# Adaptive-norm transformer block: gated FFNs around GLA and HGRN mixers

A Trainium2 kernel in raw Bass, and a series of changes to it. Each change is traced through the code, then its result is given.

The kernel runs a gated FFN over two token groups, then two GLA head pairs and four HGRN heads as a mixer, then a second gated FFN over the last 512 tokens. Weights stream through two slots: the sync queue loads `w_raw`, the scalar queue makes `w_hi`, the Vector queue makes `w_lo`, and each product is three matmuls over these halves. Modulation blocks are loaded by the Pool queue, multiplied into the small `ada_ps` in `psX` bank 2 before the first FFN and between its pairs, and evacuated by `ada_out`. The eight `psA` and `psX` banks are reused from stage to stage. Counting semaphores order the engines: `s_loaded`, `s_hi`, `s_lo` and `s_done` for the slots, and one step counter per engine inside the mixer.

## The inputs

The reference program's inputs, by name, type and shape:

~~~text
x: float32 [1, 512, 1024]
c: float32 [1, 1024]
ctx: float32 [1, 256, 1024]
c_ctx: float32 [1024]
w_ada: float32 [1, 1024, 9216]
b_ada: float32 [1, 9216]
ln_gain: float32 [1, 3, 1024]
ln_bias: float32 [1, 3, 1024]
ffn1_w_in: float32 [1, 1024, 5632]
ffn1_w_out: float32 [1, 2816, 1024]
w_mix_in: float32 [1, 1024, 4128]
gla_a2_fwd: float32 [1, 16, 256]
gla_a2_bwd: float32 [1, 16, 256]
gla_a_bias_fwd: float32 [1, 256]
gla_a_bias_bwd: float32 [1, 256]
hgrn_lb_logits: float32 [2, 2, 512]
gla_norm_gain: float32 [1, 128]
hgrn_norm_gain: float32 [1, 128]
w_mix_out: float32 [1, 1024, 1024]
ffn2_w_in: float32 [1, 1024, 5632]
ffn2_w_out: float32 [1, 2816, 1024]
~~~

## The kernel

This version passes the check below. Parts that the changes do not touch are left out, as marked.

~~~python
from contextlib import ExitStack
import concourse.bass as bass
from concourse import mybir
F32 = mybir.dt.float32
F32R = mybir.dt.float32r
I32 = mybir.dt.int32
ALU = mybir.AluOpType
ACT = mybir.ActivationFunctionType
P = 128
D = 1024
KT = D // P
FF = 2816
CTX, SEQ = 256, 512
TOK = CTX + SEQ
TC, TL = CTX // P, SEQ // P
TT = TC + TL
CHUNK = 32
NCH = TOK // CHUNK
CPT = P // CHUNK
CC = CTX // CHUNK
LC = SEQ // CHUNK
ALPHA = 2.0 ** 0.25
GLA_PAIRS, HGRN_HEADS = 2, 4
C_GQ, C_GK, C_GV, C_GG, C_LR = 0, 256, 512, 1024, 1536
C_RQ, C_RFF, C_RFB, C_RI, C_RG = 1568, 2080, 2592, 3104, 3616
R_BADA, R_GBIAS, R_LB, R_GAIN, R_C = 0, 72, 76, 92, 94
N_ROWS = 110
SLOT = 8 * 256
# ... lines 29 to 31 left out
ADA_FIRST = 8
ADA_BLOCKS = 36
SEED = 1
class Steps:
    def __init__(self, sem, names_gla, names_hgrn):
        self.sem, self.names = sem, {"G": list(names_gla), "H": list(names_hgrn)}
        self.turn = 0
    def at(self, group, name):
        kind, n = group
        base = 0 if kind == "G" else GLA_PAIRS * len(self.names["G"])
        return base + n * len(self.names[kind]) + (self.names[kind].index(name) + 1)
    def before(self, group):
        kind, n = group
        base = 0 if kind == "G" else GLA_PAIRS * len(self.names["G"])
        return base + n * len(self.names[kind])
    def start(self, group):
        self.kind, self.turn = group[0], 0
    def done(self, ins, name):
        assert self.names[self.kind][self.turn] == name, (self.names[self.kind][self.turn], name)
        self.turn += 1
        ins.then_inc(self.sem, 1)
    def end(self):
        assert self.turn == len(self.names[self.kind])
def heads_of(kind):
    return ((0, 0, 64), (1, 64, 64)) if kind == "G" else ((0, 0, 128),)
def scan_tiles(d):
    return list(range(TT)) if d == 0 else list(range(TC))[::-1] + list(range(TC, TT))[::-1]
# ... lines 59 to 101 left out
def build(nc, t, out):
    with ExitStack() as ctx:
        def sb(name, shape, dt=F32, where=ctx):
            return where.enter_context(nc.sbuf_tensor(name, shape, dt))
        def sem(name):
            return ctx.enter_context(nc.semaphore(name))
# ... lines 108 to 136 left out
        def ffn_set(where, tag, n_hidden, n):
            return (sb(f"hid_hi_{tag}", [P, n_hidden, n], F32R, where),
                    sb(f"hid_lo_{tag}", [P, n_hidden, n], F32R, where),
                    sb(f"yT_{tag}", [P, KT, n], F32, where),
                    sb(f"glu_{tag}", [P, 4, n], F32, where))
# ... lines 142 to 161 left out
        T = [work[:, i * TOK:(i + 1) * TOK] for i in range(5)]
# ... lines 163 to 169 left out
        psA = ctx.enter_context(nc.psum_tensor("psA", [P, 4, 512], F32))
        psX = ctx.enter_context(nc.psum_tensor("psX", [P, 4, 512], F32))
        turn = psX[:, 0:2, :].rearrange("p a b -> p (a b)")
        turn_y = psX[:, 2:4, :].rearrange("p a b -> p (a b)")
        ada_ps = psX[:, 2, 0:4].rearrange("p (a b) -> p a b", b=2)
        def ada_slot(b):
            return ada_slots[0 if b is None else b % 4]
        def xn_of(q):
            glu = ffn1[3] if q < 2 * TT else ffn2[3]
            return xn if q % 2 == 0 else glu[:, :, :].rearrange("p a b -> p (a b)")[:, 0:D]
        s_zero = sem("constants_set")
        s_const = sem("constants_loaded")
        s_x = sem("x_loaded")
        s_loaded = [sem(f"slot{s}_loaded") for s in range(2)]
        s_hi = [sem(f"slot{s}_hi_ready") for s in range(2)]
        s_lo = [sem(f"slot{s}_lo_ready") for s in range(2)]
        s_done = [sem(f"slot{s}_products_done") for s in range(2)]
        s_ada_first = [sem(f"ada_slot{i}_loaded") for i in range(4)]
        s_ada_loaded = sem("ada_loaded")
        s_ada_done = sem("ada_products_done")
        s_ada_out = sem("ada_evacuated")
        s_cols_ps = sem("cols_turned")
        s_cols = sem("cols_ready")
        s_silu_c = sem("silu_c_ready")
        s_lbe = sem("lb_exp_ready")
        s_own = sem("vector_chain")
        s_scale = sem("scale_ready")
        s_stat = sem("stats_ready")
        s_std = sem("std_ready")
        s_xn = sem("xn_ready")
# ... lines 200 to 230 left out
                mix_out_pair = pair + 2 * (GLA_PAIRS + HGRN_HEADS)
                pair = mix_out_pair + 2
                continue
            first, ph = 0, []
            for n in parts:
                ph.append((n, first, pair, pair + n // 2, n_in, n_out))
                pair += n // 2 + 4
                n_in += n // 2
                n_out += 4
                first += n
            ffn_phases[name] = ph
        last_pair = pair - 1
        ada_plan, ada_after, block_at = {}, [], ADA_FIRST
        for name in "AB":
            for n, _, p_in, p_out, _, _ in ffn_phases[name]:
                for start, count in ((p_in, n // 2), (p_out, 4)):
                    if block_at + count > ADA_BLOCKS:
                        continue
                    extra = (ADA_BLOCKS - ADA_FIRST) - 25 > len(ada_plan)
                    ada_plan[start] = (block_at - start, block_at + count if extra else None)
                    block_at += count + extra
            ada_after.append(block_at)
        assert block_at == ADA_BLOCKS
        y0_before, y1_before, y0_after, y1_after, y0_wait, y1_wait = {}, {}, {}, {}, {}, {}
        n0 = n_1 = 0
        for name in ("A", "B", "F"):
            ph = ffn_phases[name]
            for j, (_, _, p_in, p_out, _, _) in enumerate(ph):
                y0_after[p_in] = y0_after[p_out] = n0
                y1_before[p_in] = y1_before[p_out] = n_1
                y0_wait[p_out] = [max(n0 - 2 + 2 * u, 0) if j == 0 else n0 for u in range(2)]
                y1_wait[p_out] = [max(n_1 - 2 + 2 * u, 0) if j else n_1 for u in range(2)]
                y0_wait[p_out][0] = max(n0 - 2, 0)
                y1_wait[p_out][0] = max(n_1 - 2, 0)
# ... lines 265 to 279 left out
        def slot_view(buf, k, c):
            return buf[:, 0:k * c].rearrange("p (k c) -> p k c", c=c)
        def halves(k):
            return (0, (k + 1) // 2), ((k + 1) // 2, k)
        def mix_group_pair(g):
            return mix_pair + 2 * g[1] + (2 * GLA_PAIRS if g[0] == "H" else 0)
        block = ctx.enter_context(nc.Block())
        @block.sync
        def _(sp):
            def slot_free(s, p):
                sp.wait_ge(s_lo[s], p + SEED)
            def ffn_loads(phases, wi, wo):
                for n, first, p_in, p_out, _, _ in phases:
                    with sp.Fori(p_in, p_in + n // 2) as p:
                        for s in range(2):
                            slot_free(s, p)
                            c0 = (first - 2 * p_in) * P + s * FF
                            for a, b in halves(KT):
                                sp.dma_start(slot_view(w_raw[s], KT, 256)[:, a:b, :],
                                             wi[:, a:b, bass.ds(p * 256 + c0, 256)]).then_inc(s_loaded[s], 16)
                    with sp.Fori(p_out, p_out + 4) as p:
                        for s in range(2):
# ... lines 302 to 307 left out
            def gain_bias(s):
                for dst, name in ((gain_b, "ln_gain"), (bias_b, "ln_bias")):
                    sp.dma_start(dst, t[name][s:s + 1, :].broadcast_to([P, D])).then_inc(s_gb, 16)
# ... lines 311 to 318 left out
            sp.dma_start(ident[:, :], t["k_ident"]).then_inc(s_const, 16)
            sp.dma_start(ones[:, :], t["k_ones"]).then_inc(s_const, 16)
            sp.dma_start(cmask[:, :], t["k_cmask"]).then_inc(s_const, 16)
            sp.dma_start(smask[:, :], t["k_smask"]).then_inc(s_const, 16)
# ... lines 323 to 334 left out
            def mix_slot(s, p, *pieces):
                slot_free(s, p)
                if len(pieces) == 2:
                    for i, c0 in enumerate(pieces):
                        sp.dma_start(slot_view(w_raw[s], 2 * KT, P)[:, i * KT:(i + 1) * KT, :],
                                     wmi[:, :, bass.ds(c0, P)]).then_inc(s_loaded[s], 16)
                    return
                (c0, width), = pieces
                for a, b in halves(KT):
                    sp.dma_start(slot_view(w_raw[s], KT, width)[:, a:b, :],
                                 wmi[:, a:b, bass.ds(c0, width)]).then_inc(s_loaded[s], 16)
            for pr in range(GLA_PAIRS):
                p = mix_group_pair(("G", pr))
# ... lines 348 to 361 left out
            for i in range(2):
                p = mix_out_pair + i
                for s in range(2):
                    slot_free(s, p)
                    for a, b in halves(KT):
                        sp.dma_start(slot_view(w_raw[s], KT, 256)[:, a:b, :],
                                     wmo[:, a:b, (2 * i + s) * 256:(2 * i + s + 1) * 256]).then_inc(s_loaded[s], 16)
            sp.wait_ge(dvs.sem, dvs.before(("H", HGRN_HEADS)))
            gain_bias(1)
            ffn_loads(ffn_phases["F"], w2i, w2o)
# ... lines 372 to 375 left out
                sp.dma_start(out[i * P:(i + 1) * P, :], xtok[:, TC + i, :]).then_inc(s_out, 16)
            sp.wait_ge(s_out, 16 * TL)
        @block.gpsimd
        def _(pool):
            nc.gpsimd.memset(attT[:, :, :], 0.0).then_inc(s_zero, 1)
            nc.gpsimd.memset(eps_ln[:, :], 1e-5).then_inc(s_zero, 1)
            nc.gpsimd.memset(eps_rms[:, :], 1e-6).then_inc(s_zero, 1)
            def ada(b):
                if not isinstance(b, int):
                    pool.wait_ge(s_ada_done, b)
                elif b >= 4:
                    pool.wait_ge(s_ada_done, b if b >= ADA_FIRST else b - 3)
                first = isinstance(b, int) and b < ADA_FIRST
                pool.dma_start(ada_slot(b if first else None)[:, :, :], wad[:, :, bass.ds(b * 256, 256)]
                               ).then_inc(s_ada_first[b % 4] if first else s_ada_loaded, 16)
            for b in range(ADA_FIRST):
                ada(b)
            for name in "AB":
                for n, _, p_in, p_out, _, _ in ffn_phases[name]:
                    for start, count in ((p_in, n // 2), (p_out, 4)):
                        if start in ada_plan:
                            off, extra = ada_plan[start]
                            with pool.Fori(start + off, start + off + count) as b:
                                ada(b)
                            if extra is not None:
                                ada(extra)
            pool.wait_ge(s_xn, 2 * TT)
            nc.gpsimd.memset(ctx_part[0:32, TOK:TOK + 512], 0.0).then_inc(s_a2z, 1)
            pool.wait_ge(s_a2z, 1)
            pool.dma_start(a2[0][0:16, :], t["gla_a2_fwd"]).then_inc(s_a2, 16)
            pool.dma_start(a2[1][16:32, :], t["gla_a2_bwd"]).then_inc(s_a2, 16)
        @block.scalar
        def _(act):
            def split_hi(s, p):
                act.wait_ge(s_loaded[s], p * 32 + 32)
                act.wait_ge(s_lo[s], p + SEED)
                act.wait_ge(s_done[s], p)
                nc.scalar.activation(w_hi[s][:, :], w_raw[s][:, :], ACT.Copy).then_inc(s_hi[s], 1)
            n_stat = [0]
            def std_of():
                n_stat[0] += 1
                act.wait_ge(s_stat, n_stat[0])
                nc.scalar.activation(std[:, :], mv[:, 1:2], ACT.Sqrt, bias=eps_ln[:, :]).then_inc(s_std, 1)
# ... lines 419 to 432 left out
            def norms(posts, pres):
                for i in range(max(len(posts), len(pres))):
                    if posts:
                        std_of()
                    if posts and pres and i:
                        modulate(pres[i - 1])
                    if pres:
                        std_of()
                    if not posts and i:
                        modulate(pres[i - 1])
                if pres:
                    modulate(pres[-1])
            def ffn(phases, bufs, n, gate_count, gated, segs):
                hid_hi, _, yT, glu = bufs
                sg, hf = glu[:, 0:2, :], glu[:, 2:4, :]
                for j, (tiles, _, p_in, p_out, i0, _) in enumerate(phases):
                    with act.Fori(0, tiles // 2) as i:
                        p = i + p_in
                        act.wait_ge(s_done[0], p + 1)
                        split_hi(0, p + 1)
                        act.wait_ge(s_hf, i * 2 + 2 * i0 + SEED)
                        for u in range(2):
                            nc.scalar.activation(sg[:, u, :], psA[:, u, 0:n], ACT.Silu).then_inc(s_silu, 1)
                        act.wait_ge(s_done[1], p + 1)
                        split_hi(1, p + 1)
                        for u in range(2):
                            act.wait_ge(s_hf, i * 2 + (2 * i0 + u + 1) + SEED)
                            nc.scalar.activation(hid_hi[:, bass.ds(i * 2 + u, 1), :], hf[:, u:u + 1, :],
                                                 ACT.Copy).then_inc(s_hidhi, 1)
                    def out_pair(p, u, d):
                        act.wait_ge(s_done[0], p + 1)
                        split_hi(0, p + 1)
                        act.wait_ge(s_done[1], p + 1)
                        if j == 0:
                            for v in range(2):
                                nc.scalar.activation(yT[:, bass.ds(d + v, 1), :], psA[:, 2 * u + v:2 * u + v + 1, 0:n],
                                                     ACT.Copy).then_inc(s_y0, 1)
                    last = p_out + 3 == last_pair
                    if not last:
                        with act.Fori(0, 2) as hh:
                            for u in range(2):
                                p = hh * 2 + (p_out + u)
                                out_pair(p, u, hh * 4 + 2 * u)
                                split_hi(1, p + 1)
                    else:
                        for o in range(3):
                            out_pair(p_out + o, o % 2, 2 * o)
                            split_hi(1, p_out + o + 1)
                act.wait_ge(s_scale, gate_count)
                act.wait_ge(s_y1, y1_after[phases[0][2]] + SEED)
                for k in range(KT):
                    for v, a, b in segs:
                        ins = nc.scalar.activation(yT[:, k, a:b], yT[:, k, a:b], ACT.Copy,
                                                   scale=gate_w[:, k, v:v + 1])
                ins.then_inc(s_ygate, 1)
# ... lines 488 to 501 left out
            def mixer(g):
                kind, _ = g
                acs.start(g)
                p = mix_group_pair(g)
                prev = lambda: (act.wait_ge(dvs.sem, dvs.before(g)), act.wait_ge(pes.sem, pes.before(g)))
                def wait_self(name):
                    act.wait_ge(acs.sem, acs.at(g, name))
                def wait_dve(name):
                    act.wait_ge(dvs.sem, dvs.at(g, name))
                def wait_pe(name):
                    act.wait_ge(pes.sem, pes.at(g, name))
                def gating(d, s):
                    lat = slice(TC * P, TOK)
# ... lines 515 to 524 left out
                if kind == "G":
                    pr = g[1]
                    act.wait_ge(s_done[0], p + 1)
                    split_hi(0, p + 1)
                    acs.done(nc.scalar.activation(T[1][:, 0:2 * n1].rearrange("p (a b) -> p a b", b=n1),
                                                  psA[:, 0:2, 0:n1], ACT.Copy), "k")
                    act.wait_ge(s_done[1], p + 1)
                    acs.done(nc.scalar.activation(qf[:, :], psA[:, 2, :], ACT.Copy, scale=64.0 ** -0.5), "q")
                    if pr == 0:
# ... lines 534 to 555 left out
                else:
                    act.wait_ge(s_done[0], p + 1)
                    split_hi(0, p + 1)
                    acs.done(nc.scalar.activation(T[0].rearrange("p (a b) -> p a b", b=n1),
                                                  psA[:, 0:2, 0:n1], ACT.Sigmoid), "sig0")
                    act.wait_ge(s_done[1], p + 1)
                    split_hi(1, p + 1)
                    acs.done(nc.scalar.activation(tail[1][:, :].rearrange("p (a b) -> p a b", b=n1),
                                                  psA[:, 2:4, 0:n1], ACT.Sigmoid), "sig1")
                    for d in range(2):
                        wait_dve(f"f{d}")
                        acs.done(nc.scalar.activation(T[3], T[0], ACT.Ln), f"ln{d}")
                        gating(d, 1.0)
                for i, _, _ in heads_of(kind):
                    act.wait_ge(s_done[0], p + 2)
                    src = psX[:, 0:2, 0:n1] if kind == "H" else psA[:, 2 * i:2 * i + 2, 0:n1]
                    if i == 1:
                        wait_pe("vT0")
                    acs.done(nc.scalar.activation(vf.rearrange("p (a b) -> p a b", b=n1), src, ACT.Copy), f"vf{i}")
                    if i == 0:
                        split_hi(0, p + 2)
                        act.wait_ge(s_done[1], p + 2)
                        if kind == "H":
                            acs.done(nc.scalar.activation(qf[:, :], psX[:, 2, :], ACT.Sigmoid), "sigq")
                            acs.done(nc.scalar.activation(gates[0][:, :], psX[:, 3, :], ACT.Sigmoid), "sigg0")
                        split_hi(1, p + 2)
                    wait_pe(f"vT{i}")
                    acs.done(nc.scalar.activation(vtok[i][:, 0:4, :], psX[:, 0, :].rearrange("p (a b) -> p a b", b=P),
                                                  ACT.Copy), f"vt{i}a")
                    acs.done(nc.scalar.activation(vtok[i][:, 4:6, :],
                                                  psX[:, 1, 0:2 * P].rearrange("p (a b) -> p a b", b=P),
                                                  ACT.Copy), f"vt{i}b")
                if kind == "G":
                    for i in range(2):
                        acs.done(nc.scalar.activation(gates[i][:, :], psX[:, 2 + i, :], ACT.Sigmoid), f"sigg{i}")
                for i, _, _ in heads_of(kind):
                    wait_pe(f"o{TL - 1}{i}")
                    if i == 1:
                        wait_pe("ms0")
                    acs.done(nc.scalar.activation(T[0][:, 0:SEQ], psX[:, 2 + i, :], ACT.Square), f"sq{i}")
                    wait_pe(f"ms{i}")
                    if i == 1:
                        wait_dve("on0")
                    acs.done(nc.scalar.activation(T[2][:, 0:SEQ], psA[:, i, :], ACT.Ln, bias=eps_rms[:, :],
                                                  scale=1.0 / P), f"lnms{i}")
                    wait_self(f"lnms{i}")
                    acs.done(nc.scalar.activation(T[3][:, 0:SEQ], T[2][:, 0:SEQ], ACT.Exp, scale=-0.5), f"rinv{i}")
                acs.end()
            for pr in range(GLA_PAIRS):
                mixer(("G", pr))
            with act.Fori(0, HGRN_HEADS) as h:
                mixer(("H", h))
            act.wait_ge(dvs.sem, dvs.before(("H", HGRN_HEADS)))
            for k in range(KT):
                nc.scalar.activation(h_hi[:, k, TC * P:TOK], mT[:, k, :], ACT.Copy).then_inc(s_mhi, 1)
            act.wait_ge(s_m, KT)
            act.wait_ge(s_scale, 4)
            for i in range(2):
                p = mix_out_pair + i
                for s in range(2):
                    act.wait_ge(s_done[s], p + 1)
                    split_hi(s, p + 1)
                    for u in range(2):
# ... lines 619 to 625 left out
        def _(dve):
            own = [0]
            def link(ins):
                own[0] += 1
                ins.then_inc(s_own, 1)
                dve.wait_ge(s_own, own[0])
            def split_lo(s, p):
                dve.wait_ge(s_hi[s], p + 1)
                nc.vector.tensor_tensor(w_lo[s][:, :], w_raw[s][:, :], w_hi[s][:, :].bitcast(F32),
                                        ALU.subtract).then_inc(s_lo[s], 1)
            def ada_out(b):
                dve.wait_ge(s_ada_done, b + 1)
                bias = cols[:, bass.ds(b * 2, 2)].unsqueeze(2).to_broadcast([P, 2, 2])
                nc.vector.tensor_tensor(mods[:, bass.ds(b * 2, 2), :], ada_ps, bias, ALU.add).then_inc(s_ada_out, 1)
            n_stat = [0]
            def normalize(src, dst, done):
# ... lines 642 to 672 left out
            def norms(posts, pres):
                for i in range(max(len(posts), len(pres))):
                    if posts:
                        post(posts[i])
                    if posts and pres and i:
                        low_part(pres[i - 1])
                    if pres:
                        pre(pres[i])
                    if not posts and i:
                        low_part(pres[i - 1])
                if pres:
                    low_part(pres[-1])
            def scale_of(s):
                dve.wait_ge(s_ada_out, min(12 * s + 8, ADA_BLOCKS))
                dve.wait_ge(s_mod, (0, TT, 2 * TT)[s])
                nc.vector.tensor_scalar(scale1[:, :, :], mods[:, 24 * s:24 * s + 8, :], 1.0, None,
                                        ALU.add).then_inc(s_scale, 1)
            def gate_of(s):
                dve.wait_ge(s_ada_out, 12 * s + 12)
                nc.vector.tensor_scalar(gate_w[:, :, :], mods[:, 24 * s + 16:24 * s + 24, :],
                                        1.0 if s == 1 else 0.5, None, ALU.mult).then_inc(s_scale, 1)
            def ffn(phases, bufs, n):
                hid_hi, hid_lo, yT, glu = bufs
                sg, hf = glu[:, 0:2, :], glu[:, 2:4, :]
                for j, (tiles, _, p_in, p_out, i0, _) in enumerate(phases):
                    with dve.Fori(0, tiles // 2) as i:
                        p = i + p_in
                        split_lo(0, p + 1)
                        dve.wait_ge(s_done[1], p + 1)
                        dve.wait_ge(s_hid, i * 2 + 2 * i0 + SEED)
                        for u in range(2):
                            dve.wait_ge(s_silu, i * 2 + (2 * i0 + u + 1) + SEED)
                            nc.vector.tensor_tensor(hf[:, u, :], psA[:, 2 + u, 0:n], sg[:, u, :],
                                                    ALU.mult).then_inc(s_hf, 1)
                        split_lo(1, p + 1)
                        for u in range(2):
                            dve.wait_ge(s_hidhi, i * 2 + (2 * i0 + u + 1))
                            nc.vector.tensor_tensor(hid_lo[:, bass.ds(i * 2 + u, 1), :], hf[:, u:u + 1, :],
                                                    hid_hi[:, bass.ds(i * 2 + u, 1), :].bitcast(F32),
                                                    ALU.subtract).then_inc(s_hid, 1)
                        if p_in in ada_plan:
                            ada_out(p + ada_plan[p_in][0])
                    if p_in in ada_plan and ada_plan[p_in][1] is not None:
                        ada_out(ada_plan[p_in][1])
                    def out_pair(p, u, d):
                        split_lo(0, p + 1)
                        dve.wait_ge(s_done[1], p + 1)
                        if j:
                            for v in range(2):
                                y = yT[:, bass.ds(d + v, 1), :]
                                nc.vector.tensor_tensor(y, psA[:, 2 * u + v:2 * u + v + 1, 0:n], y,
                                                        ALU.add).then_inc(s_y1, 1)
                    if j:
                        dve.wait_ge(s_y0, y0_after[p_out] + SEED)
                        dve.wait_ge(s_y1, y1_before[p_out] + SEED)
                    if p_out + 3 == last_pair:
                        for o in range(3):
                            out_pair(p_out + o, o % 2, 2 * o)
                            split_lo(1, p_out + o + 1)
                        dve.wait_ge(s_done[1], p_out + 4)
                        for v in range(2):
                            y = yT[:, 6 + v:7 + v, :]
                            nc.vector.tensor_tensor(y, psA[:, 2 + v:3 + v, 0:n], y, ALU.add).then_inc(s_y1, 1)
                    else:
                        with dve.Fori(0, 2) as hh:
                            for u in range(2):
                                p = hh * 2 + (p_out + u)
                                out_pair(p, u, hh * 4 + 2 * u)
                                split_lo(1, p + 1)
                                if p_out in ada_plan:
                                    ada_out(p + ada_plan[p_out][0])
                    if p_out in ada_plan and ada_plan[p_out][1] is not None:
                        ada_out(ada_plan[p_out][1])
            for ring in (s_lo[0], s_lo[1], s_hf, s_hid, s_y1):
                dve.sem_inc(ring, SEED)
            dve.wait_ge(s_cols_ps, 1)
            nc.vector.tensor_copy(cols[:, :], psX[:, 3, 0:N_ROWS]).then_inc(s_cols, 1)
            dve.wait_ge(s_cols, 1)
            lg = cols[:, R_LB:R_LB + 16].rearrange("p (d l h) -> p d l h", d=2, l=2)
# ... lines 752 to 779 left out
            def mixer(g):
# ... lines 781 to 783 left out
                def wait_self(name):
                    dve.wait_ge(dvs.sem, dvs.at(g, name))
                def wait_act(name):
                    dve.wait_ge(acs.sem, acs.at(g, name))
                def wait_pe(name):
                    dve.wait_ge(pes.sem, pes.at(g, name))
                dve.wait_ge(dvs.sem, dvs.before(g))
                dve.wait_ge(pes.sem, pes.before(g))
                dve.wait_ge(acs.sem, acs.before(g))
                if kind == "H":
                    nc.vector.tensor_copy(lbh[:, 0, :], lb[:, :, bass.ds(n, 1)].rearrange("p a b -> p (a b)"))
# ... lines 795 to 836 left out
                if kind == "H":
                    wait_act("sigg0")
                    dvs.done(nc.vector.scalar_tensor_tensor(out=qf[:, :], in0=qf[:, :], scalar=128.0 ** -0.5,
                                                            in1=psX[:, 2, :], op0=ALU.mult, op1=ALU.mult), "q")
# ... lines 841 to 926 left out
        def _(pe):
            def product(dst, w_h, w_l, x_h, x_l, start, stop):
                nc.tensor.matmul(dst, w_l, x_h, start=start, stop=False)
                nc.tensor.matmul(dst, w_h, x_l, start=False, stop=False)
                return nc.tensor.matmul(dst, w_h, x_h, start=False, stop=stop)
            def project(s, view, c, width, cells):
                for dst, a, n in cells:
                    for k in range(KT):
                        ins = product(dst, view(w_hi[s])[:, k, c:c + width], view(w_lo[s])[:, k, c:c + width],
                                      h_hi[:, k, a:a + n], h_lo[:, k, a:a + n], k == 0, k == KT - 1)
                return ins
            def ada(b):
                first = isinstance(b, int) and b < ADA_FIRST
                w_a = ada_slot(b if first else None)
                if first:
                    pe.wait_ge(s_ada_first[b % 4], 16 * (b // 4 + 1))
                else:
                    pe.wait_ge(s_ada_loaded, b * 16 - 16 * (ADA_FIRST - 1))
                pe.wait_ge(s_ada_out, b)
                for j in range(2):
                    for k in range(KT):
                        ins = nc.tensor.matmul(ada_ps[:, j, :], w_a[:, k, j * P:(j + 1) * P],
                                               small[:, k:16:KT], start=k == 0, stop=k == KT - 1)
                ins.then_inc(s_ada_done, 1)
            def pre(q):
                pe.wait_ge(s_xn, q + 1)
                pe.wait_ge(s_mod, q)
                for k in range(KT):
                    ins = nc.tensor.transpose(turn[:, k * P:(k + 1) * P], xn_of(q)[:, k * P:(k + 1) * P], ident[:, :])
                ins.then_inc(s_turned, 1)
            def post(q, yT, c0):
# ... lines 958 to 960 left out
                ins.then_inc(s_yturned, 1)
            def norms(posts, pres, yT=None):
                for i in range(len(posts) or len(pres)):
                    if posts and i == 0:
                        post(posts[0], yT, 0)
                    if i + 1 < len(posts):
                        post(posts[i + 1], yT, (i + 1) * P)
                    if pres:
                        pre(pres[i])
            def ffn(phases, bufs, n, c0):
                hid_hi, hid_lo, yT, _ = bufs
                view = lambda w: slot_view(w, KT, 256)
                for j, (tiles, _, p_in, p_out, i0, _) in enumerate(phases):
                    if j:
                        pe.wait_ge(s_y0, y0_after[p_in] + SEED)
                        pe.wait_ge(s_y1, y1_before[p_in] + SEED)
                    with pe.Fori(0, tiles // 2) as i:
                        p = i + p_in
                        for s, free in ((0, s_silu), (1, s_hf)):
                            pe.wait_ge(s_lo[s], p + 1 + SEED)
                            pe.wait_ge(free, i * 2 + 2 * i0 + SEED)
                            for u in range(2):
                                ins = project(s, view, u * P, P, [(psA[:, 2 * s + u, 0:n], c0, n)])
                            ins.then_inc(s_done[s], 1)
                        if p_in in ada_plan:
                            ada(p + ada_plan[p_in][0])
                    if p_in in ada_plan and ada_plan[p_in][1] is not None:
                        ada(ada_plan[p_in][1])
                    pe.wait_ge(s_hid, 2 * i0 + tiles + SEED)
                    def out_pair(p, u):
                        kk = tiles // 2
                        for s in range(2):
                            pe.wait_ge(s_lo[s], p + 1 + SEED)
                            for v in range(2):
                                for k in range(kk):
                                    hk = s * kk + k
                                    c = slice(v * P, (v + 1) * P)
                                    ins = product(psA[:, 2 * u + v, 0:n], slot_view(w_hi[s], kk, 256)[:, k, c],
                                                  slot_view(w_lo[s], kk, 256)[:, k, c], hid_hi[:, hk, :],
                                                  hid_lo[:, hk, :], hk == 0, hk == tiles - 1)
                            ins.then_inc(s_done[s], 1)
                    with pe.Fori(0, 2) as hh:
                        for u in range(2):
                            p = hh * 2 + (p_out + u)
                            if j == 0:
                                pe.wait_ge(s_y0, hh * 4 + y0_wait[p_out][u] + SEED)
                            else:
                                pe.wait_ge(s_y1, hh * 4 + y1_wait[p_out][u] + SEED)
                            out_pair(p, u)
                            if p_out in ada_plan:
                                ada(p + ada_plan[p_out][0])
                    if p_out in ada_plan and ada_plan[p_out][1] is not None:
                        ada(ada_plan[p_out][1])
            pe.wait_ge(s_const, 16 * 13)
            nc.tensor.transpose(psX[:, 3, 0:N_ROWS], rows[0:N_ROWS, :], ident[0:N_ROWS, 0:N_ROWS]).then_inc(s_cols_ps, 1)
            pe.wait_ge(s_silu_c, 1)
            for b in range(ADA_FIRST):
                ada(b)
            norms([], range(TT))
            pe.wait_ge(s_h, TT)
            for g, (t0, nt) in enumerate(FFN1_GROUPS):
                ffn(ffn_phases["AB"[g]], ffn1, n1, t0 * P)
                pe.wait_ge(s_ygate, g + 1)
                pe.wait_ge(s_ada_out, ada_after[g])
                norms(range(t0, t0 + nt), range(TT + t0, TT + t0 + nt), ffn1[2])
            def mixer(g):
                kind, n = g
                pes.start(g)
                p = mix_group_pair(g)
                heads = heads_of(kind)
                def wait_act(name):
                    pe.wait_ge(acs.sem, acs.at(g, name))
                def wait_dve(name):
                    pe.wait_ge(dvs.sem, dvs.at(g, name))
                def all_tokens(bank):
                    return [(psA[:, bank, 0:n1], 0, n1), (psA[:, bank + 1, 0:n1], n1, n1)]
                pe.wait_ge(acs.sem, acs.before(g))
                pe.wait_ge(dvs.sem, dvs.before(g))
                one = lambda w: slot_view(w, KT, P)
                second = lambda w: slot_view(w, 2 * KT, P)[:, KT:2 * KT, :]
                wide = lambda w: slot_view(w, KT, 256)
                x_all = [(psX[:, 0, 0:n1], 0, n1), (psX[:, 1, 0:n1], n1, n1)]
                pe.wait_ge(s_lo[0], p + 1 + SEED)
                if kind == "H":
                    project(0, one, 0, P, all_tokens(0)).then_inc(s_done[0], 1)
                    pe.wait_ge(s_lo[1], p + 1 + SEED)
                    project(1, one, 0, P, all_tokens(2)).then_inc(s_done[1], 1)
                    pe.wait_ge(s_lo[0], p + 2 + SEED)
                    project(0, one, 0, P, x_all).then_inc(s_done[0], 1)
                    pe.wait_ge(s_lo[1], p + 2 + SEED)
                    project(1, one, 0, P, [(psX[:, 2, :], TC * P, SEQ)])
                    project(1, second, 0, P, [(psX[:, 3, :], TC * P, SEQ)]).then_inc(s_done[1], 1)
                else:
                    ins = project(0, one, 0, P, all_tokens(0))
                    if n == 0:
                        ins = project(0, second, 0, P, [(psA[:, 2, :], TC * P, SEQ)])
                    ins.then_inc(s_done[0], 1)
                    pe.wait_ge(s_lo[1], p + 1 + SEED)
                    if n == 0:
                        low = lambda w: slot_view(w, KT, 32)
                        ins = project(1, low, 0, 32, [(psX[0:32, i, 0:n1], i * n1, n1) for i in range(2)])
                    else:
                        ins = project(1, one, 0, P, [(psA[:, 2, :], TC * P, SEQ)])
                    ins.then_inc(s_done[1], 1)
                    pe.wait_ge(s_lr, 1)
                    pe.wait_ge(s_a2, 32)
# ... lines 1067 to 1073 left out
                    for i in range(2):
                        ins = project(0, wide, i * P, P, all_tokens(2 * i))
                    ins.then_inc(s_done[0], 1)
                    wait_act("z1")
                    pe.wait_ge(s_lo[1], p + 2 + SEED)
                    for i in range(2):
                        ins = project(1, wide, i * P, P, [(psX[:, 2 + i, :], TC * P, SEQ)])
                    ins.then_inc(s_done[1], 1)
                for i, _, _ in heads:
                    wait_act(f"vf{i}")
# ... lines 1084 to 1094 left out
                    else:
                        wait_dve(f"kt{m - 2}")
                    tt = scan_tiles(d)[s]
                    pes.done(nc.tensor.transpose(psX[:, d, 0:P], tail[d][:, tt * P:(tt + 1) * P], ident[:, :]),
                             f"T{m}")
                turn_tail(0)
                for m in range(2 * TT):
                    if m + 1 < 2 * TT:
                        turn_tail(m + 1)
                    s, d = m // 2, m % 2
                    tt = scan_tiles(d)[s]
                    wait_dve(f"kt{m}")
                    if s:
                        wait_dve(f"S{d}_{s * CPT - 1}")
                    for c in range(CPT):
                        for i, p0, pn in heads:
                            ins = nc.tensor.matmul(psA[p0:p0 + pn, d, c * P:(c + 1) * P],
                                                   kt4[d][:, c, p0:p0 + pn], vtok[i][:, tt, :],
                                                   start=True, stop=True, skip_group_check=True)
                    pes.done(ins, f"U{m}")
                wait_dve("qdec1")
                for d in range(2):
                    wait_dve(f"S{d}_{NCH - 2}")
                seq = [(a, i) for a in range(TL) for i, _, _ in heads]
                for at, (tt, i) in enumerate(seq):
                    _, p0, pn = heads[i]
                    cols_t = slice(tt * P, (tt + 1) * P)
                    for d in range(2):
                        if at:
# ... lines 1124 to 1131 left out
                        if d == 0:
                            pes.done(ins, f"intra{tt}{i}0")
                    for d in range(2):
                        for c in range(CPT):
                            ch = tt * CPT + c
                            m = ch if d == 0 else LC - 1 - ch
                            cc = slice(ch * CHUNK, (ch + 1) * CHUNK)
                            ins = nc.tensor.matmul(o[:, cc], St[d][p0:p0 + pn, m, :], qdec[d][p0:p0 + pn, cc],
                                                   start=False, stop=True, skip_group_check=True)
                    pes.done(ins, f"o{tt}{i}")
                for i, _, _ in heads:
                    wait_act(f"sq{i}")
                    pes.done(nc.tensor.matmul(psA[:, i, :], ones[:, :], T[0][:, 0:SEQ], start=True, stop=True),
                             f"ms{i}")
                pes.end()
            pe.wait_ge(s_h, 2 * TT)
            for pr in range(GLA_PAIRS):
                mixer(("G", pr))
            with pe.Fori(0, HGRN_HEADS) as h:
                mixer(("H", h))
            pe.wait_ge(s_m, KT)
            pe.wait_ge(acs.sem, acs.before(("H", HGRN_HEADS)))
            for i in range(2):
                for s in range(2):
                    pe.wait_ge(s_lo[s], mix_out_pair + i + 1 + SEED)
                    if i:
                        pe.wait_ge(s_mo, 2 * s + 2)
                    for u in range(2):
                        ins = project(s, lambda w: slot_view(w, KT, 256), u * P, P,
                                      [(psA[:, 2 * s + u, :], TC * P, SEQ)])
                    ins.then_inc(s_done[s], 1)
            pe.wait_ge(s_mo, KT)
            norms(range(TT, TT + TL), range(2 * TT, 2 * TT + TL), mT)
# ... lines 1165 to 1168 left out
def position_rows():
# ... lines 1170 to 1172 left out
    def emb(n):
        a = np.arange(n).astype(np.float32)[:, None] * omega.astype(np.float32)[None, :]
        return np.concatenate([np.sin(a), np.cos(a)], axis=-1).astype(np.float32)
    return emb(SEQ // 64), np.tile(emb(64), (2, 1))
def constants():
# ... lines 1178 to 1182 left out
    return {
# ... lines 1184 to 1186 left out
        "k_smask": np.tile(starts[None, :], (P, 1)).astype(mybir.dt.np(mybir.dt.bfloat16)),
# ... lines 1188 to 1191 left out
def kernel(**inputs):
# ... lines 1193 to 1205 left out
    tensors = {n: nc.dram_tensor(n, a.shape, mybir.dt.from_np(a.dtype), kind="ExternalInput").ap()
               for n, a in arrays.items()}
    out = nc.dram_tensor("out", (SEQ, D), F32, kind="ExternalOutput").ap()
# ... lines 1209 to 1212 left out
~~~

## The check

Each version is built for the chip and then run in the instruction-level simulator with its race detector on. The run must end, and the outputs must be finite and agree with the reference within bounds. A version can fail by a data race (a PSUM bank conflict among them), a semaphore race, a deadlock, NaN or inf, wrong values, a read of memory that it has not written, or a refusal by the build. The simulator fills memory that was never written with NaN and refuses most reads of bytes that still belong to an earlier tile.

## Change 1, to the kernel above

~~~diff
--- before.py
+++ after.py
@@ -184,7 +184,6 @@
         s_hi = [sem(f"slot{s}_hi_ready") for s in range(2)]
         s_lo = [sem(f"slot{s}_lo_ready") for s in range(2)]
         s_done = [sem(f"slot{s}_products_done") for s in range(2)]
-        s_ada_first = [sem(f"ada_slot{i}_loaded") for i in range(4)]
         s_ada_loaded = sem("ada_loaded")
         s_ada_done = sem("ada_products_done")
         s_ada_out = sem("ada_evacuated")
@@ -240,7 +239,7 @@
                 first += n
             ffn_phases[name] = ph
         last_pair = pair - 1
-        ada_plan, ada_after, block_at = {}, [], ADA_FIRST
+        ada_plan, block_at = {}, ADA_FIRST
         for name in "AB":
             for n, _, p_in, p_out, _, _ in ffn_phases[name]:
                 for start, count in ((p_in, n // 2), (p_out, 4)):
@@ -249,7 +248,6 @@
                     extra = (ADA_BLOCKS - ADA_FIRST) - 25 > len(ada_plan)
                     ada_plan[start] = (block_at - start, block_at + count if extra else None)
                     block_at += count + extra
-            ada_after.append(block_at)
         assert block_at == ADA_BLOCKS
         y0_before, y1_before, y0_after, y1_after, y0_wait, y1_wait = {}, {}, {}, {}, {}, {}
         n0 = n_1 = 0
@@ -385,9 +383,8 @@
                     pool.wait_ge(s_ada_done, b)
                 elif b >= 4:
                     pool.wait_ge(s_ada_done, b if b >= ADA_FIRST else b - 3)
-                first = isinstance(b, int) and b < ADA_FIRST
-                pool.dma_start(ada_slot(b if first else None)[:, :, :], wad[:, :, bass.ds(b * 256, 256)]
-                               ).then_inc(s_ada_first[b % 4] if first else s_ada_loaded, 16)
+                pool.dma_start(ada_slot(b if isinstance(b, int) and b < ADA_FIRST else None)[:, :, :],
+                               wad[:, :, bass.ds(b * 256, 256)]).then_inc(s_ada_loaded, 16)
             for b in range(ADA_FIRST):
                 ada(b)
             for name in "AB":
@@ -936,12 +933,8 @@
                                       h_hi[:, k, a:a + n], h_lo[:, k, a:a + n], k == 0, k == KT - 1)
                 return ins
             def ada(b):
-                first = isinstance(b, int) and b < ADA_FIRST
-                w_a = ada_slot(b if first else None)
-                if first:
-                    pe.wait_ge(s_ada_first[b % 4], 16 * (b // 4 + 1))
-                else:
-                    pe.wait_ge(s_ada_loaded, b * 16 - 16 * (ADA_FIRST - 1))
+                w_a = ada_slot(b if isinstance(b, int) and b < ADA_FIRST else None)
+                pe.wait_ge(s_ada_loaded, b * 16 + 16)
                 pe.wait_ge(s_ada_out, b)
                 for j in range(2):
                     for k in range(KT):
@@ -1021,7 +1014,7 @@
             for g, (t0, nt) in enumerate(FFN1_GROUPS):
                 ffn(ffn_phases["AB"[g]], ffn1, n1, t0 * P)
                 pe.wait_ge(s_ygate, g + 1)
-                pe.wait_ge(s_ada_out, ada_after[g])
+                pe.wait_ge(s_ada_out, 12 * (g + 1) + 8 if g == 0 else ADA_BLOCKS)
                 norms(range(t0, t0 + nt), range(TT + t0, TT + t0 + nt), ffn1[2])
             def mixer(g):
                 kind, n = g
~~~

The change replaces the four `s_ada_first` semaphores with the single `s_ada_loaded`, counted over all blocks, and replaces `ada_after[g]` with a fixed formula. Two things are to be checked: whether `s_ada_loaded` reaching `b * 16 + 16` implies that block `b` itself has landed in its `ada_slot`, and whether the new `s_ada_out` count covers every `ada_ps` block evacuated before `norms` writes `turn_y`.

On the Pool queue `ada(0)` to `ada(3)` meet no wait, because `elif b >= 4` passes them by. Four transfers into four slots are in flight together, and each adds 16 to `s_ada_loaded`, 64 in all. The tensor queue's `ada(0)` waits for `b * 16 + 16`, which is 16. The Trainium skill's DMA page states that each of a Pool transfer's 16 engines posts one increment when its own share lands, and that nothing orders transfers across engines. The first sixteen increments can include some from blocks 1, 2 and 3 while slot 0 is still partly unfilled.

The first group's `norms` now waits for 20 evacuations. It also stands behind `pe.wait_ge(s_ygate, g + 1)`, whose activations read `gate_w`. `gate_of(0)` needs 12 evacuations, more than the 8 before `ffn`, so it follows the group's whole `ffn` on the Vector queue, every `ada_out` included. The second group waits for all 36, so this place is ordered.

The break is the first tensor wait on `s_ada_loaded`: passing it does not mean that block 0 has landed.

Verdict: it fails with a semaphore race.

Result: the version failed with a semaphore race.

~~~text
SemaphoreRace: PE (I-4499) waits for semaphore $111 ada_loaded >= 16, which can be met by Pool (I-657) (incremented it to 16) and also by Pool (I-660) (incremented it to 64): on hardware the wait may pass after either.
~~~

## Change 2, to the kernel above

~~~diff
--- before.py
+++ after.py
@@ -1104,11 +1104,11 @@
                     s, d = m // 2, m % 2
                     tt = scan_tiles(d)[s]
                     wait_dve(f"kt{m}")
-                    if s:
-                        wait_dve(f"S{d}_{s * CPT - 1}")
+                    if s >= 2:
+                        wait_dve(f"S{d}_{(s - 1) * CPT - 1}")
                     for c in range(CPT):
                         for i, p0, pn in heads:
-                            ins = nc.tensor.matmul(psA[p0:p0 + pn, d, c * P:(c + 1) * P],
+                            ins = nc.tensor.matmul(psA[p0:p0 + pn, 2 * (s % 2) + d, c * P:(c + 1) * P],
                                                    kt4[d][:, c, p0:p0 + pn], vtok[i][:, tt, :],
                                                    start=True, stop=True, skip_group_check=True)
                     pes.done(ins, f"U{m}")
@@ -1141,7 +1141,7 @@
                     pes.done(ins, f"o{tt}{i}")
                 for i, _, _ in heads:
                     wait_act(f"sq{i}")
-                    pes.done(nc.tensor.matmul(psA[:, i, :], ones[:, :], T[0][:, 0:SEQ], start=True, stop=True),
+                    pes.done(nc.tensor.matmul(psX[:, i, :], ones[:, :], T[0][:, 0:SEQ], start=True, stop=True),
                              f"ms{i}")
                 pes.end()
             pe.wait_ge(s_h, 2 * TT)
~~~

The change alternates the `U` products between two pairs of `psA` banks by the parity of `s`, relaxes their wait on `S` by one step, and moves the `ms` matmul to `psX`. Two things are to be checked: whether the Vector engine's state updates read the bank each `U` product was written to, and whether the `lnms` activations read the bank that `ms` writes.

`U{m}` with even `s` still goes to `psA` banks 0 and 1, and with `s` = 1, 3, 5 to banks 2 and 3. The diff edits tensor-queue lines only, so Vector updates that took every step from bank `d` keep that address and miss the odd steps' products. What they find there is an earlier step's finite product. A stale finite product is a wrong value, not a NaN, and shows when outputs are compared.

`ms{i}` now writes `psX[:, i, :]`. The scalar queue passes `wait_pe(f"ms{i}")` and then applies `ACT.Ln` to `psA[:, i, :]`, a line the diff leaves alone. For `i` = 0 that is bank 0, whose last printed writer is `U8` (`s` = 4, `d` = 0): four 128-column products per head, 512 columns on 128 partitions. Their `vtok` factor descends from `vf`, a plain `ACT.Copy` of a projection, so they carry both signs, unlike a sum of squares.

An `eps_rms` of 1e-6 lifts almost no negative value above zero. The logarithm of a negative argument is NaN, so `lnms0` of the first GLA pair produces NaN, ahead of any output comparison.

Verdict: it produces NaN or inf.

Result: the version produced NaN or inf.

~~~text
NonfiniteError: dt.float32@psA_set:[[2048, 128], [1, 512]]_acted has 32784 nan elements, 50.0244140625%
~~~

## Change 3, to the kernel above

~~~diff
--- before.py
+++ after.py
@@ -1021,7 +1021,7 @@
             for g, (t0, nt) in enumerate(FFN1_GROUPS):
                 ffn(ffn_phases["AB"[g]], ffn1, n1, t0 * P)
                 pe.wait_ge(s_ygate, g + 1)
-                pe.wait_ge(s_ada_out, ada_after[g])
+                pe.wait_ge(s_ada_out, 12 * (g + 1) + 8 if g == 0 else ADA_BLOCKS)
                 norms(range(t0, t0 + nt), range(TT + t0, TT + t0 + nt), ffn1[2])
             def mixer(g):
                 kind, n = g
~~~

The change replaces the `s_ada_out` count `ada_after[g]`, awaited by the tensor queue before each `norms` of the first FFN, with 20 for the first group and `ADA_BLOCKS` for the second. Two things are to be checked: whether the count covers every block that `ada` has put in `ada_ps` before `post` writes `turn_y`, and whether the awaited count is reached by blocks already issued.

Eight blocks are issued before `ffn`. `FF = 2816` is 22 hidden tiles, so the first group's input loops add 11 and each output loop four: at least 23, more than the awaited 20. `pe.wait_ge(s_ada_out, b)` in `ada` leaves only the last block open. The line above covers that one: `s_ygate` rises after activations that read `gate_w` behind `act.wait_ge(s_scale, gate_count)`. `gate_of(0)` writes `gate_w` once `s_ada_out` reaches 12, and blocks from 8 on belong to `ffn`'s loops, so it follows the Vector queue's whole `ffn`, last `ada_out` included. The Trainium skill's PSUM page calls that queue strict FIFO, so bank 2 has been read before `post` writes `turn_y`.

For the second group, `assert block_at == ADA_BLOCKS` fixes `ada_after[1]` at 36, the same number as the new expression.

Both counts can be reached: 20 is below 23, and 36 is where the plan ends. Those blocks are issued on the tensor queue ahead of the wait, and from block 8 on they are evacuated inside the Vector queue's `ffn`, which awaits nothing from the `norms` that follow it.

Verdict: it passes the check.

Result: the version passed the check.
